# GQA attention: grouping of the PV products, staging of the transposed probabilities, and the bank for the affinity transposes

A Trainium2 kernel in Tile, reviewed for correctness before it was run.

## The reference

~~~python
import math
import jax, jax.numpy as jnp
from jax import lax
import numpy as np
D_MODEL = 1024
BATCH = 1
SEQ = 512
DEPTH = 1
GRID_W = 64
HEAD_DIM = 64
NA_HEADS = 8
NA_KH_MAX = 8
NA_KW = 16
NA_QBLK = 16
NA_BAND = 2 * NA_KW
NA_W = NA_HEADS * HEAD_DIM
GQA_HEADS = 8
GQA_KV_HEADS = 2
GQA_QBLK = 128
ROPE_THETA = 10000.0
GQA_Q_W = GQA_HEADS * HEAD_DIM
GQA_KV_W = GQA_KV_HEADS * HEAD_DIM
MEM_TOKENS = 256
MEM_HEADS = 4
MEM_HEAD_DIM = 128
MEM_W = MEM_HEADS * MEM_HEAD_DIM
N_BRANCH = 3
BRANCH_WIDTH = 512
GATE_W = N_BRANCH * D_MODEL
IN_W = 3 * NA_W + GQA_Q_W + 2 * GQA_KV_W + MEM_W + GATE_W
N_EXPERTS = 16
EC_CAPACITY_FACTOR = 2
D_FF_EXPERT = 1024
LN_EPS = 1e-5
RMS_EPS = 1e-6
DN_ALPHA = (2 * DEPTH) ** 0.25
DN_BETA = (8 * DEPTH) ** -0.25
NEG_INF = -1e30
kernel_name = "hybrid_natten_gqa_mem_ec_moe_deepnorm"
def _split_points():
    sizes = (NA_W, NA_W, NA_W, GQA_Q_W, GQA_KV_W, GQA_KV_W, MEM_W)
    return tuple(int(v) for v in np.cumsum(sizes))
def layer_norm(x, g, b):
    xf = x.astype(jnp.float32)
    mu = jnp.mean(xf, axis=-1, keepdims=True)
    var = jnp.mean(jnp.square(xf - mu), axis=-1, keepdims=True)
    return ((xf - mu) * lax.rsqrt(var + LN_EPS) * g.astype(jnp.float32) + b.astype(jnp.float32)).astype(x.dtype)
def rms_norm(x, g):
    xf = x.astype(jnp.float32)
    ms = jnp.mean(jnp.square(xf), axis=-1, keepdims=True)
    return (xf * lax.rsqrt(ms + RMS_EPS) * g.astype(jnp.float32)).astype(x.dtype)
def axial_rope_tables(seq_len):
    t = jnp.arange(seq_len)
    row = (t // GRID_W).astype(jnp.float32)
    col = (t % GRID_W).astype(jnp.float32)
    half = HEAD_DIM // 2
    inv = ROPE_THETA ** (-jnp.arange(0, half, 2, dtype=jnp.float32) / half)
    ang = jnp.concatenate([row[:, None] * inv, col[:, None] * inv], axis=-1)
    return jnp.cos(ang), jnp.sin(ang)
def apply_rope(x, cos, sin):
    xf = x.astype(jnp.float32)
    x1, x2 = xf[..., 0::2], xf[..., 1::2]
    c, s = cos[None, :, None, :], sin[None, :, None, :]
    out = jnp.stack([x1 * c - x2 * s, x1 * s + x2 * c], axis=-1).reshape(x.shape)
    return out.astype(x.dtype)
def neighbourhood_attention(q, k, v, rpb):
    S, H, dh = q.shape
    rows = S // GRID_W
    kh = min(NA_KH_MAX, rows)
    ncb = GRID_W // NA_QBLK
    qg = q.reshape(rows, ncb, NA_QBLK, H, dh)
    kg = k.reshape(rows, GRID_W, H, dh)
    vg = v.reshape(rows, GRID_W, H, dh)
    r = jnp.arange(rows)
    row_start = jnp.clip(r - kh // 2, 0, rows - kh)
    key_rows = row_start[:, None] + jnp.arange(kh)
    cb = jnp.arange(ncb)
    band_start = jnp.clip(cb * NA_QBLK - NA_KW // 2, 0, GRID_W - NA_BAND)
    key_cols = band_start[:, None] + jnp.arange(NA_BAND)
    ri = key_rows[:, None, :, None]
    ci = key_cols[None, :, None, :]
    k_blk = kg[ri, ci]
    v_blk = vg[ri, ci]
    qcol = cb[:, None] * NA_QBLK + jnp.arange(NA_QBLK)
    col_start = jnp.clip(qcol - NA_KW // 2, 0, GRID_W - NA_KW)
    kc = key_cols[:, None, :]
    in_win = (kc >= col_start[:, :, None]) & (kc < col_start[:, :, None] + NA_KW)
    dr = key_rows - r[:, None]
    dc = jnp.clip(kc - qcol[:, :, None] + NA_KW - 1, 0, 2 * NA_KW - 2)
    bias = rpb[:, (dr + NA_KH_MAX - 1)[:, None, None, :, None], dc[None, :, :, None, :]]
    scores = jnp.einsum('rcqhd,rckwhd->hrcqkw', qg, k_blk,
                        preferred_element_type=jnp.float32) * (1.0 / math.sqrt(dh))
    scores = jnp.where(in_win[None, None, :, :, None, :], scores + bias.astype(jnp.float32), NEG_INF)
    p = jax.nn.softmax(scores, axis=(-2, -1))
    out = jnp.einsum('hrcqkw,rckwhd->rcqhd', p.astype(v.dtype), v_blk)
    return out.reshape(S, H * dh)
def gqa_attention(q, k, v, q_gain, k_gain, cos, sin):
    q = apply_rope(rms_norm(q, q_gain), cos, sin)
    k = apply_rope(rms_norm(k, k_gain), cos, sin)
    B, S, Hq, dh = q.shape
    hkv = k.shape[2]
    grp = Hq // hkv
    nblk = S // GQA_QBLK
    qb = q.reshape(B, nblk, GQA_QBLK, hkv, grp, dh).transpose(1, 0, 3, 4, 2, 5)
    scale = 1.0 / math.sqrt(dh)
    def block(qi):
        s = jnp.einsum('bkgqd,bskd->bkgqs', qi, k, preferred_element_type=jnp.float32) * scale
        p = jax.nn.softmax(s, axis=-1)
        return jnp.einsum('bkgqs,bskd->bqkgd', p.astype(v.dtype), v)
    out = lax.map(block, qb)
    return out.transpose(1, 0, 2, 3, 4, 5).reshape(B, S, Hq * dh)
def memory_attention(q, mk, mv):
    B, S, H, dm = q.shape
    s = jnp.einsum('bshd,bmhd->bhsm', q, mk, preferred_element_type=jnp.float32) * (1.0 / math.sqrt(dm))
    p = jax.nn.softmax(s, axis=-1)
    return jnp.einsum('bhsm,bmhd->bshd', p.astype(mv.dtype), mv).reshape(B, S, H * dm)
def expert_choice_ffn(x, w_router, w_gate_up, w_down):
    B, T, D = x.shape
    cap = EC_CAPACITY_FACTOR * T // N_EXPERTS
    logits = jnp.einsum('btd,de->bte', x, w_router, preferred_element_type=jnp.float32)
    aff = jax.nn.softmax(logits, axis=-1)
    gate, idx = lax.top_k(jnp.swapaxes(aff, 1, 2), cap)
    bidx = jnp.arange(B)[:, None, None]
    xs = x[bidx, idx]
    h = jnp.einsum('becd,edf->becf', xs, w_gate_up)
    hg, hu = jnp.split(h, 2, axis=-1)
    ye = jnp.einsum('becf,efd->becd', jax.nn.silu(hg) * hu, w_down)
    ye = ye * gate[..., None].astype(ye.dtype)
    return jnp.zeros_like(x).at[bidx, idx].add(ye)
def setup_inputs(seed: int = 0) -> dict:
    key = jax.random.key(seed)
    ks = jax.random.split(key, 20)
    def nrm(k, shape, scale):
        return jax.random.normal(k, shape, jnp.float32) * scale
    return {
        "x": nrm(ks[0], (BATCH, SEQ, D_MODEL), 1.0),
        "mem": nrm(ks[1], (BATCH, MEM_TOKENS, D_MODEL), 1.0),
        "w_in": nrm(ks[2], (DEPTH, D_MODEL, IN_W), D_MODEL ** -0.5),
        "b_gate": nrm(ks[3], (DEPTH, GATE_W), 0.1),
        "na_rpb": nrm(ks[4], (DEPTH, NA_HEADS, 2 * NA_KH_MAX - 1, 2 * NA_KW - 1), 0.05),
        "gqa_q_gain": 1.0 + nrm(ks[5], (DEPTH, HEAD_DIM), 0.1),
        "gqa_k_gain": 1.0 + nrm(ks[6], (DEPTH, HEAD_DIM), 0.1),
        "w_mem_kv": nrm(ks[7], (DEPTH, D_MODEL, 2 * MEM_W), D_MODEL ** -0.5),
        "w_branch": nrm(ks[8], (DEPTH, N_BRANCH, BRANCH_WIDTH, D_MODEL), BRANCH_WIDTH ** -0.5),
        "w_out": nrm(ks[9], (DEPTH, D_MODEL, D_MODEL), D_MODEL ** -0.5 * DN_BETA),
        "ln1_g": 1.0 + nrm(ks[10], (DEPTH, D_MODEL), 0.1),
        "ln1_b": nrm(ks[11], (DEPTH, D_MODEL), 0.02),
        "w_router": nrm(ks[12], (DEPTH, D_MODEL, N_EXPERTS), D_MODEL ** -0.5),
        "w_gate_up": nrm(ks[13], (DEPTH, N_EXPERTS, D_MODEL, 2 * D_FF_EXPERT), D_MODEL ** -0.5),
        "w_down": nrm(ks[14], (DEPTH, N_EXPERTS, D_FF_EXPERT, D_MODEL), D_FF_EXPERT ** -0.5 * DN_BETA),
        "ln2_g": 1.0 + nrm(ks[15], (DEPTH, D_MODEL), 0.1),
        "ln2_b": nrm(ks[16], (DEPTH, D_MODEL), 0.02),
    }
def reference(x, mem, w_in, b_gate, na_rpb, gqa_q_gain, gqa_k_gain, w_mem_kv, w_branch, w_out,
              ln1_g, ln1_b, w_router, w_gate_up, w_down, ln2_g, ln2_b):
    B, S, D = x.shape
    M = mem.shape[1]
    cos, sin = axial_rope_tables(S)
    for l in range(DEPTH):
        z = jnp.einsum('bsd,df->bsf', x, w_in[l])
        q_na, k_na, v_na, q_g, k_g, v_g, q_m, gate_logits = jnp.split(z, _split_points(), axis=-1)
        rpb = na_rpb[l]
        y_na = lax.map(lambda qkv: neighbourhood_attention(qkv[0], qkv[1], qkv[2], rpb),
                       (q_na.reshape(B, S, NA_HEADS, HEAD_DIM),
                        k_na.reshape(B, S, NA_HEADS, HEAD_DIM),
                        v_na.reshape(B, S, NA_HEADS, HEAD_DIM)))
        y_gqa = gqa_attention(q_g.reshape(B, S, GQA_HEADS, HEAD_DIM),
                              k_g.reshape(B, S, GQA_KV_HEADS, HEAD_DIM),
                              v_g.reshape(B, S, GQA_KV_HEADS, HEAD_DIM),
                              gqa_q_gain[l], gqa_k_gain[l], cos, sin)
        mkv = jnp.einsum('bmd,df->bmf', mem, w_mem_kv[l])
        mk, mv = jnp.split(mkv, 2, axis=-1)
        y_mem = memory_attention(q_m.reshape(B, S, MEM_HEADS, MEM_HEAD_DIM),
                                 mk.reshape(B, M, MEM_HEADS, MEM_HEAD_DIM),
                                 mv.reshape(B, M, MEM_HEADS, MEM_HEAD_DIM))
        branches = jnp.stack([y_na, y_gqa, y_mem], axis=2)
        proj = jnp.einsum('bsgk,gkd->bsgd', branches, w_branch[l])
        gates = jax.nn.sigmoid(gate_logits + b_gate[l]).reshape(B, S, N_BRANCH, D)
        merged = jnp.sum(gates * proj, axis=2)
        mix = jnp.einsum('bsd,de->bse', merged, w_out[l])
        x = layer_norm(DN_ALPHA * x + mix, ln1_g[l], ln1_b[l])
        ffn = expert_choice_ffn(x, w_router[l], w_gate_up[l], w_down[l])
        x = layer_norm(DN_ALPHA * x + ffn, ln2_g[l], ln2_b[l])
    return x
_drawn_inputs = setup_inputs
def setup_inputs(seed=0):
    import zlib
    import numpy as np
    out = dict(_drawn_inputs(seed))
    spreads = {}
    factors = {'b_gate': 8.0,
     'na_rpb': 26.693,
     'gqa_q_gain': 8.0,
     'gqa_k_gain': 8.0,
     'ln1_b': 2.799,
     'ln2_b': 2.869}
    for name, (base, spread) in spreads.items():
        noise = np.random.default_rng([zlib.crc32(name.encode()), seed]).standard_normal(out[name].shape)
        drawn = base * np.exp(spread * noise) if base else spread * noise
        out[name] = __import__('jax').numpy.asarray(drawn.astype(out[name].dtype))
    for name, factor in factors.items():
        out[name] = (out[name] * factor).astype(out[name].dtype)
    return out
~~~

## The kernel before

This version passed the check below.

Parts that the change does not touch are left out, as marked.

~~~python
import math
from contextlib import ExitStack
import concourse.bass as bass
import concourse.tile as tile
from concourse import mybir
from concourse.masks import make_identity
from concourse._compat import with_exitstack
F32 = mybir.dt.float32
F32R = mybir.dt.float32r
F16 = mybir.dt.float16
I32 = mybir.dt.int32
AF = mybir.ActivationFunctionType
ALU = mybir.AluOpType
AX = mybir.AxisListType
PSUM = bass.MemoryType.PSUM
P = 128
D = 1024
S = 512
KD = 8
NT = 4
NEXP = 16
CAP = 64
DN_ALPHA = 2.0 ** 0.25
LN_EPS = 1e-5
RMS_EPS = 1e-6
NEG = -1e30
RSQRT_SEED = float(0x5F3759DF)
RSQRT_SEED_NEG = float(0x5F3759DF - (1 << 30) - (1 << 22))
N_UNITS = 74
RING = ("E0", "A2", "A3", "A0", "A1", "B0", "B1", "A8", "P", "PT", "A4", "raw", "G0a", "G0b", "G1a", "N", "X", "lo", "A7", "G1b", "Ma",
        "Mb", "VS", "bf")
ONCE = ("G1a", "G1b", "lo")
LEAVE = {"VS": 9, "bf": 9, "Mb": 11}
LAST_ROWS = "Mb"
PAIRED = {"X": ("lo2", "hi3"), "N": ("hiB", "hm")}
N_EARLY = 12
HOMES = {30: "E0", 31: "A5", 32: "A6", 33: "bf", N_UNITS - 1: "A7"}
X_SCALE = 1024.0
A_SCALE = 16384.0
@with_exitstack
def layer_kernel(ctx: ExitStack, tc: tile.TileContext, xt, xn, first0, wu, bgate, rpb, gains, wrt,
                 lnp, lnt, wgu, wdn, csn, nmask, tri, iota, out, dbg=None):
    nc = tc.nc
    dbg = dbg or {}
    def dump(name, ap):
        if name in dbg:
            nc.sync.dma_start(dbg[name], ap)
    cp = ctx.enter_context(tc.tile_pool(name="cp", bufs=1))
    rp = ctx.enter_context(tc.tile_pool(name="rp", bufs=1))
    sp = ctx.enter_context(tc.tile_pool(name="sp", bufs=4))
    ps = ctx.enter_context(tc.tile_pool(name="ps", bufs=1, space=PSUM))
    ctx.enter_context(tc.manual_schedule())
    def R(tag, shape, name, dt=F32, bufs=None):
        return rp.tile(shape, dt, name=name, tag=tag, bufs=bufs)
    PS_BUFS = {"mm": 3, "S0": 1, "S1": 1, "T0": 1, "T1": 1, "Y": 1}
# ... lines 56 to 69 left out
    def PB(tag, name, shape=(P, 512), ix=None):
# ... lines 71 to 75 left out
        return ps.tile(list(shape), F32, name=name, tag=tag, bufs=PS_BUFS[tag])
    def small(shape, name, dt=F32, bufs=2):
        return sp.tile(shape, dt, name=name, tag=name, bufs=bufs)
# ... lines 79 to 101 left out
    twins = {}
    def twin(tag, dt=F32):
        if tag not in twins:
            twins[tag] = [R(tag, [P, 2, 1024], f"{tag}_twin", dt), 0]
# ... lines 106 to 110 left out
    class Stream:
        AHEAD_DMA = 2
# ... lines 113 to 118 left out
        def _dma(self):
# ... lines 120 to 124 left out
            else:
                t = twin("raw")
            nc.sync.dma_start(t, wu[i])
            self.raw[i] = t
# ... lines 129 to 156 left out
    def lo_tile(i):
        if i % 3 == 2:
            return R("lo2", [P, 1024], f"wlo{i}", F32R)
        return twin("lo", F32R)
    after = {}
    ws = Stream()
# ... lines 163 to 193 left out
    ident = cp.tile([P, P], F32, name="ident")
# ... lines 195 to 202 left out
    gain_t = consts[:, 256:384].rearrange("p (a d) -> p a d", a=2)
    nc.sync.dma_start(gain_t, bass.AP(tensor=gains.tensor, offset=gains.offset, ap=[[0, P], [64, 2], [1, 64]]))
    nc.gpsimd.tensor_scalar(gain_t[:, 0], gain_t[:, 0], 0.125, None, op0=ALU.mult)
    mask_t = consts[:, 384:480].rearrange("p (a d) -> p a d", a=3)
# ... lines 207 to 210 left out
    iota_t = cp.tile([P, CAP + 48], F32, name="iota_t")[:, :CAP]
    nc.sync.dma_start(iota_t, iota)
    lnT = cp.tile([P, 5, KD], F32, name="lnT")
    nc.sync.dma_start(lnT[:, :2], lnt)
    gT = cp.tile([P, KD], F32, name="gT")
# ... lines 216 to 246 left out
    ST = {}
    def g_mem():
        ST["A5"] = R("A5", [P, 2, 1024], "mkzs")
        ST["A6"] = R("A6", [P, 2, 1024], "mvzs")
        mk = R("bf", [P, 2, 4, 256], "mkT", F32R)
        mv = ST["A6"][:, 0].rearrange("p (m f) -> p m f", m=2)
        qm = [R(t, [P, 4, S], f"qmT{t}", F32R) for t in ("A2", "Ma")]
# ... lines 254 to 433 left out
            if pre:
                yield from pre(jp)
    def g_na_qk(hp):
        if hp == 0:
            ST["nqk"] = R("A0", [P, 4, S], "nqk", F32R)
            ST["nklo"] = R("A1", [P, 2, S], "nklo", F32R)
        st, klo = ST["nqk"], ST["nklo"]
        for i in range(2):
            u, = ws.take()
            ws.prefetch()
            acc = PB("mm", f"nqk{hp}{i}")
            t_unit(acc, u, xh, xl)
            yield
            for h in range(2):
                hb = 64 * h
                lb = 64 - hb
                src = acc[hb:hb + 64]
                if i == 0:
                    q = st[:, h]
                    nc.scalar.activation(q[hb:hb + 64], src, AF.Copy, scale=0.125)
                    nc.vector.scalar_tensor_tensor(q[lb:lb + 64], src, 0.125, q[hb:hb + 64].bitcast(F32),
                                                   op0=ALU.mult, op1=ALU.subtract)
                else:
                    k = st[:, 2 + h]
                    nc.scalar.copy(k[hb:hb + 64], src)
                    nc.scalar.copy(k[lb:lb + 64], src)
                    for o in (hb, lb):
                        nc.vector.tensor_tensor(klo[o:o + 64, h], src, k[o:o + 64].bitcast(F32), op=ALU.subtract)
    def g_na_gates():
        sg = [R("A4", [P, 4, S], "sg0"), R("A7", [P, 4, S], "sg1")]
        ST["sg"] = sg
        for j in range(8):
            ev = gate_piece(0, j, sg[j // 4][:, j % 4])
            yield
            ev()
    def recip_norm(pt, sm, heads):
        rc = small([P, 2], "rc")
        nc.vector.reciprocal(rc, sm)
        for h in range(2):
            nc.vector.tensor_scalar(heads(h), heads(h), rc[:, h:h + 1], None, op0=ALU.mult)
    class MemUnit:
        GROUP = 1
        def __init__(self, hp, m):
            self.hp, self.m = hp, m
        def S(self):
            self.s = PB("S", f"ms{self.hp}{self.m}", (P, 2, 256))
            for h in range(2):
                hh = 2 * self.hp + h
                qh, ql = (t[:, hh, self.m * P:(self.m + 1) * P] for t in ST["qmT"])
                kh, kl = (ST["mkT"][:, i, hh] for i in range(2))
                nc.tensor.matmul(self.s[:, h], qh, kh, start=True, stop=False)
                nc.tensor.matmul(self.s[:, h], qh, kl, start=False, stop=False)
                nc.tensor.matmul(self.s[:, h], ql, kh, start=False, stop=True)
        def soft(self):
            self.p = twin("P")[:, :512].rearrange("p (h c) -> p h c", h=2)
            nm = small([P, 2], "nm")
            self.sm = small([P, 2], "sm")
            nc.vector.tensor_reduce(nm, self.s, axis=AX.X, op=ALU.max, negate=True)
            for h in range(2):
                nc.scalar.activation(self.p[:, h], self.s[:, h], AF.Exp, bias=nm[:, h:h + 1],
                                     accum_out=self.sm[:, h:h + 1])
        def norm(self):
            recip_norm(self.p, self.sm, lambda h: self.p[:, h])
        def T(self):
            self.t = PB("T", f"mt{self.hp}{self.m}", (P, 4, P))
            for i in range(4):
                nc.tensor.transpose(self.t[:, i], self.p[:, i // 2, (i % 2) * P:(i % 2 + 1) * P], ident)
        def tev(self):
            self.pt = twin("PT")[:, :512].rearrange("p (k c) -> p k c", k=4)
            nc.vector.tensor_copy(self.pt, self.t)
        def PV(self, _):
            self.y = PB("Y", f"my{self.hp}{self.m}", (P, 2, P))
            for h in range(2):
                hh = 2 * self.hp + h
                for kc in range(2):
                    nc.tensor.matmul(self.y[:, h], ST["mv"][:, kc, hh * P:(hh + 1) * P], self.pt[:, 2 * h + kc],
                                     start=(kc == 0), stop=(kc == 1))
        def yev(self, _):
            yh, yl = ST["y2"]
            d = (slice(None), slice(2 * self.hp, 2 * self.hp + 2), slice(self.m * P, (self.m + 1) * P))
            hi_lo(yh[d], yl[d], self.y)
    class GqaUnit:
        GROUP = 2
        def __init__(self, hp, m):
            self.hp, self.m = hp, m
        def S(self):
            self.s = []
            for h in range(2):
                g = self.hp // 2
                tok = slice(self.m * P, (self.m + 1) * P)
                q = ST["qs"][g][:, 2 * (self.hp % 2) + h, tok]
                s = PB("S", f"gs{self.hp}{self.m}{h}")
                nc.tensor.matmul(s, q, ST["khh"][:, g], start=True, stop=False)
                nc.tensor.matmul(s, q, ST["klo"][:, g], start=False, stop=True)
                self.s.append(s)
        def soft(self):
            self.p = twin("P").rearrange("p (h c) -> p h c", h=2)
            self.sm = small([P, 2], "sm")
            nm = small([P, 2], "nm")
            for h in range(2):
                nc.vector.tensor_reduce(nm[:, h:h + 1], self.s[h], axis=AX.X, op=ALU.max, negate=True)
                nc.scalar.activation(self.p[:, h], self.s[h], AF.Exp, bias=nm[:, h:h + 1],
                                     accum_out=self.sm[:, h:h + 1])
        def norm(self):
            recip_norm(self.p, self.sm, lambda h: self.p[:, h])
        def T(self):
            self.t = []
            for h in range(2):
                t = PB("T", f"gt{self.hp}{self.m}{h}", (P, 4, P))
                for kc in range(4):
                    nc.tensor.transpose(t[:, kc], self.p[:, h, kc * P:(kc + 1) * P], ident)
                self.t.append(t)
        def tev(self):
            self.pt = twin("PT").rearrange("p (h k c) -> p h k c", h=2, k=4)
            nc.vector.tensor_copy(self.pt[:, 0], self.t[0])
            nc.scalar.copy(self.pt[:, 1], self.t[1])
        def PV(self, group):
            self.y = PB("Y", f"gy{self.hp}{self.m}")
            kvh = self.hp // 2
            for j, u in enumerate(group):
                for kc in range(4):
                    for h in range(2):
                        nc.tensor.matmul(self.y[h * 64:h * 64 + 64, j * P:(j + 1) * P],
                                         ST["vg"][:, kc, kvh * 64:kvh * 64 + 64], u.pt[:, h, kc],
                                         start=(kc == 0), stop=(kc == 3))
        def yev(self, group):
            yh, yl = ST["y1"]
            n = len(group) * P
            d = (slice(None), self.hp, slice(self.m * P, self.m * P + n))
            hi_lo(yh[d], yl[d], self.y[:, :n])
    def na_bias(hp):
        bf = R("bf", [P, 2, 8, 48], f"bf{hp}")
        for bq in range(2):
            for c in range(8):
                p0 = bq * 64 + c
                nc.sync.dma_start(bf[p0:p0 + 57:8], bass.AP(
                    tensor=rpb.tensor, offset=rpb.offset + 2 * hp * 8 * 63 + 15 - 8 * bq - c,
                    ap=[[64 * 63, 8], [63, 16], [1, 48]]))
        bm = R("A8" if hp % 2 == 0 else "B1", [P, 2, 3, 256], f"bm{hp}")
        for ty in range(3):
            for h in range(2):
                nc.gpsimd.tensor_tensor(
                    bm[:, h, ty].rearrange("p (b r c) -> p r b c", b=4, r=8),
                    bf[:, h, :, 16 - 8 * ty:48 - 8 * ty].rearrange("p r (b c) -> p r b c", b=4),
                    mask_t[:, ty, None, :].to_broadcast([P, 8, 32]).rearrange("p r (b c) -> p r b c", b=4),
                    op=ALU.add)
        ST[f"bm{hp}"] = bm
    class NaUnit:
        BLK = (0, 1, 3, 4)
        GROUP = 2
        def __init__(self, hp, cp2):
            self.hp, self.cp2 = hp, cp2
            self.id = f"{hp}{cp2}"
        def S(self):
            self.s = [PB("S", f"ns{self.id}{h}", (P, 2, 256)) for h in range(2)]
            for i in range(2):
                cb = 2 * self.cp2 + i
                k0 = self.BLK[cb] * 64
                q = [ST["nqk"][:, h, cb * P:(cb + 1) * P] for h in range(2)]
                for h in range(2):
                    nc.tensor.matmul(self.s[h][:, i], q[h], ST["nqk"][:, 2 + h, k0:k0 + 256], start=True, stop=False)
                for h in range(2):
                    nc.tensor.matmul(self.s[h][:, i], q[h], ST["nklo"][:, h, k0:k0 + 256], start=False, stop=True)
        def soft(self):
            self.p = twin("P").rearrange("p (h i c) -> p h i c", h=2, i=2)
            nm = small([P, 2, 2], "nm4")
            self.sm = small([P, 2, 2], "sm4")
            bm = ST[f"bm{self.hp}"]
            for h in range(2):
                nc.vector.tensor_tensor(self.p[:, h], self.s[h], bm[:, h, self.cp2:self.cp2 + 2], op=ALU.add)
                nc.vector.tensor_reduce(nm[:, h], self.p[:, h], axis=AX.X, op=ALU.max, negate=True)
                for i in range(2):
                    nc.scalar.activation(self.p[:, h, i], self.p[:, h, i], AF.Exp, bias=nm[:, h, i:i + 1],
                                         accum_out=self.sm[:, h, i:i + 1])
        def norm(self):
            rc = small([P, 2, 2], "rc4")
            nc.vector.reciprocal(rc, self.sm)
            for h in range(2):
                for i in range(2):
                    nc.vector.tensor_scalar(self.p[:, h, i], self.p[:, h, i], rc[:, h, i:i + 1], None, op0=ALU.mult)
        def T(self):
            self.t = [PB("T", f"nt{self.id}{h}", (P, 4, P)) for h in range(2)]
            for h in range(2):
                for i in range(2):
                    for kc in range(2):
                        nc.tensor.transpose(self.t[h][:, 2 * i + kc], self.p[:, h, i, kc * P:(kc + 1) * P], ident)
        def tev(self):
            self.pt = twin("PT").rearrange("p (h k c) -> p h k c", h=2, k=4)
            nc.vector.tensor_copy(self.pt[:, 0], self.t[0])
            nc.scalar.copy(self.pt[:, 1], self.t[1])
        def PV(self, group):
            self.y = PB("Y", f"ny{self.id}", (P, 4, P))
            for u in group:
                u.products(self.y[:, 2 * (u.cp2 - self.cp2):])
        def products(self, y):
            for i in range(2):
                cb = 2 * self.cp2 + i
                for kc in range(2):
# ... lines 632 to 635 left out
                    for h in range(2):
                        hh = 2 * self.hp + h
                        nc.tensor.matmul(y[h * 64:h * 64 + 64, i], vt[:, hh * 64:hh * 64 + 64],
                                         self.pt[:, h, 2 * i + kc], start=(kc == 0), stop=(kc == 1))
        def yev(self, group):
            yh, yl = ST["y0"]
# ... lines 642 to 644 left out
    class Attn:
# ... lines 646 to 651 left out
        def step(self):
            u = self.units.pop(0) if self.units else None
            a, b = self.last, self.ready
            if u is None and a is None and not b:
                return False
            if b and len(b) < b[0].GROUP and (u or a):
                b = []
            if u:
                u.S()
            if b and b[0].GROUP > 1:
                b[0].PV(b)
            if a:
                a.T()
            if b and b[0].GROUP == 1:
                b[0].PV(b)
            if u:
                u.soft()
            if a:
                a.tev()
            if u:
                u.norm()
            if b:
                b[0].yev(b)
                self.ready = []
            if a:
                self.ready = self.ready + [a]
            self.last = u
            return True
        def drain(self):
            while self.step():
                pass
    at = Attn()
    def run(gen, every=0.0, delay=0):
        acc = -every * delay
        for _ in gen:
            acc += every
            while acc >= 1.0:
                acc -= 1.0
                at.step()
            if bg:
                bg.pop(0)()
    class Ring:
        def __init__(self):
            self.order = []
            for e in range(NEXP):
                lead = {NEXP - 2: 3, NEXP - 1: 1}.get(e, 4)
                self.order += [("gu", e, k) for k in range(lead)]
                if e:
                    self.order += [("dn", e - 1, k) for k in range(4)]
                self.order += [("gu", e, k) for k in range(lead, KD)]
            self.order += [("dn", NEXP - 1, k) for k in range(4)]
            self.free = list(RING)
            self.n = 0
            self.t = {}
            self.tag = {}
            self.leave = {t: self.order.index(("gu", e, 0)) for t, e in LEAVE.items()}
        def load(self):
            i = self.n
            kind, e, k = key = self.order[i]
            tag = self.tag[key] = self.free.pop(0)
            if kind == "gu":
                src = wgu[e, k * P:(k + 1) * P, :].rearrange("p (j n) -> p j n", j=2)
            else:
                src = wdn[e, k].rearrange("p (j n) -> p j n", j=2)
            if tag in PAIRED:
                t = [R(g, [P, D], f"{kind}{e}_{k}_{j}") for j, g in enumerate(PAIRED[tag])]
            else:
                full = R(tag, [P, 2, D], f"{kind}{e}_{k}")
                t = [full[:, j] for j in range(2)]
            if tag in PAIRED or i == len(self.order) - 1:
                for j in range(2):
                    nc.sync.dma_start(t[j], src[:, j])
            else:
                nc.sync.dma_start(full, src)
            self.t[key] = t
            self.n += 1
        def upto(self, n):
            while self.free and self.n < min(n, len(self.order)):
                self.load()
        def more(self, limit):
            self.upto(min(limit, self.n + 1))
        def get(self, *key):
            return self.t.pop(key)
        def done(self, *key):
            tag = self.tag.pop(key)
            if tag not in ONCE and not (tag in LEAVE and self.order.index(key) >= self.leave[tag]):
                self.free.append(tag)
            self.upto(len(self.order))
    ring = Ring()
    for i in range(7):
        after[N_UNITS - 14 + i] = [lambda: ring.more(7)]
    run(g_mem())
    ST["y2"] = (R("A0", [P, 4, S], "ymh", F32R), R("A1", [P, 4, S], "yml", F32R))
    at.add([MemUnit(hp, m) for hp in range(2) for m in range(NT)])
    run(g_gqa(), 0.85)
    at.drain()
    dump("ymh", ST["y2"][0].bitcast(F32))
    ST["y1"] = (R("A2", [P, 4, S], "ygh", F32R), R("A3", [P, 4, S], "ygl", F32R))
    at.add([GqaUnit(hp, m) for hp in range(4) for m in range(NT)])
    run(g_branch(2, True), 1.0, 4)
    run(g_na_v(), 1.0)
    at.drain()
    na_bias(0)
    run(g_na_qk(0))
    at.add([NaUnit(0, i) for i in range(2)])
    dump("vg", ST["vg"]); dump("v_na", ST["v_na"])
    dump("ygh", ST["y1"][0].bitcast(F32))
    ST["y0"] = (R("A5", [P, 4, S], "ynh", F32R), R("A6", [P, 4, S], "ynl", F32R))
    def between(jp):
        while at.units:
            at.step()
        if jp < 3:
            na_bias(jp + 1)
            yield from g_na_qk(jp + 1)
            at.add([NaUnit(jp + 1, i) for i in range(2)])
    run(g_branch(1, False, between), 0.5)
    rt = R("bf", [P, 32, 64], "rt")
    aff, pos = (cp.tile([P, NT, NEXP], F32, name=n) for n in ("aff", "pos"))
    wr_t = rt[:, 12:14].rearrange("p a (k e) -> p (a k) e", e=NEXP)
    nc.sync.dma_start(wr_t, wrt)
    lnr = rt[:32, 14:16].rearrange("p a b -> p (a b)")
    nc.sync.dma_start(lnr, lnp.rearrange("a (j n) -> (a j) n", n=P))
    top = rt[:48, 16]
    msk = rt[:, 18].bitcast(F16).rearrange("p (m a e) -> p m a e", m=NT, a=2)
    ones_h = rt[:, 19].bitcast(F16)
    id32 = cp.tile([64, 32], F32R, name="id32")
    lnhl = cp.tile([64, P], F32R, name="lnhl")
    def ln_split():
        for i in (0, 32):
            nc.scalar.copy(id32[i:i + 32], ident[i:i + 32, i:i + 32])
        hi_lo(lnhl[0:32], lnhl[32:64], lnr)
    cnt = rt[:, 2:4].rearrange("p a (m e) -> p m a e", m=NT)
    st_all = rt[:, 5:7].rearrange("p a b -> p (a b)")[:, :96].rearrange("p (m q s) -> p m q s", m=NT, q=4)
    ones_f = rt[:, 7:9].rearrange("p a b -> p (a b)")
    nc.gpsimd.memset(ones_f, 1.0)
    lgA = rt[:, 9].rearrange("p (m e) -> p m e", m=NT)
    rb = rt[:, 10][:, :NEXP]
    wsum = rt[:, 10][:, NEXP:3 * NEXP].rearrange("p (a e) -> p a e", a=2)
    nc.gpsimd.memset(ones_h, 1.0)
    wg_t = rt[:, 2:4].rearrange("p a (k e) -> p (a k) e", e=NEXP)
    wb_t = rt[:, 0:2].rearrange("p a (k e) -> p (a k) e", e=NEXP)
    wg_g = rt[:, 27:31].rearrange("p a b -> p (a b)").rearrange("p (k e) -> p k e", e=32)
    nc.gpsimd.memset(wg_g, 0.0)
    fold = rt[:, 31, :NEXP]
    wps = []
    def router_scale():
        nc.vector.tensor_reduce(fold, ident.rearrange("p (j e) -> p e j", e=32)[:, :NEXP], axis=AX.X, op=ALU.add)
        for i, w in enumerate((wg_t, wb_t)):
            nc.vector.tensor_tensor(w, wr_t, lnT[:, i, :, None].to_broadcast([P, KD, NEXP]), op=ALU.mult)
            nc.vector.tensor_reduce(wsum[:, i], w.rearrange("p k e -> p e k"), axis=AX.X, op=ALU.add)
    def router_sums():
        wps.append(PB("mm", "wps")[:, :2 * NEXP])
        nc.tensor.matmul(wps[0], ones_f, wsum.rearrange("p a e -> p (a e)"), start=True, stop=True)
    def router_centre():
        nc.vector.tensor_copy(rb, wps[0][:, NEXP:])
        nc.vector.scalar_tensor_tensor(wg_g[:, :, :NEXP], wps[0][:, None, :NEXP].to_broadcast([P, KD, NEXP]), -1.0 / D, wg_t,
                                       op0=ALU.mult, op1=ALU.add)
    bg.extend([lambda: None, router_scale, lambda: None, router_sums, router_centre, ln_split])
    run(g_na_gates(), 1.0)
    at.drain()
    dump("ynh", ST["y0"][0].bitcast(F32))
    dump("macc", ST["macc"])
    mhl = [R(t, [P, 2, KD, P], f"mhl{m}", F32R) for m, t in enumerate(("G0a", "G0b", "G1a", "G1b"))]
    macc = ST["macc"]
    def g_na_proj():
        for jp in range(4):
            u, = ws.take()
            ws.prefetch()
            for jj in range(2):
                j = 2 * jp + jj
                acc = proj_piece(u, jj, *ST["y0"], f"pr0{j}")
                yield
                tmp = R("tmp", [P, S], f"tm0{j}", bufs=2)
                nc.vector.scalar_tensor_tensor(tmp, ST["sg"][j // 4][:, j % 4], 1.0, acc, op0=ALU.add, op1=ALU.mult)
                nc.vector.tensor_tensor(tmp, tmp, macc[:, j], op=ALU.add)
                for m in range(NT):
                    nc.scalar.copy(mhl[m][:, 0, j], tmp[:, m * P:(m + 1) * P])
                    nc.gpsimd.tensor_tensor(mhl[m][:, 1, j], tmp[:, m * P:(m + 1) * P], mhl[m][:, 0, j].bitcast(F32),
                                            op=ALU.subtract)
    tri_t = R("VS", [P, NT, S], "tri_t", F16)
    nc.scalar.dma_start(tri_t, tri)
# ... lines 833 to 835 left out
        nc.sync.dma_start(X1[h], xn[:, 2 * h:2 * h + 2])
    def x1(m):
        return X1[m // 2][:, m % 2]
    for i, f in enumerate((lambda: load_x1(0), lambda: load_x1(1), lambda: ring.more(8), lambda: ring.more(9),
                           lambda: ring.more(10))):
        after[N_UNITS - 5 + i] = [f]
    run(g_na_proj())
    a01, a23 = (rt[:48, i:j].rearrange("p a b -> p (a b)") for i, j in ((22, 24), (24, 27)))
    nc.gpsimd.memset(a01, 0.0)
    nc.gpsimd.memset(a23, 0.0)
    XT, LG = {}, {}
    mvs = rt[:, 20, :2 * NT].rearrange("p (m a) -> p m a", m=NT)
    rs_h, rs_y, rs_a, nmx, sme, rce = (rt[:, 20, 8 * i:8 * i + NT] for i in range(1, 7))
    def r_transpose(m, k0, n=4):
        t = R("tmp", [P, n, P], f"x1T{m}{k0}", bufs=2)
        tp = PB("T", f"x1t{m}{k0}", (P, n, P))
        for j in range(n):
            k = k0 + j
            nc.tensor.transpose(tp[:, j], x1(m)[:, k * P:(k + 1) * P], ident)
            XT[m, k] = t[:, j]
        nc.scalar.copy(t, tp)
    lgt = R("t", [P, NT, P], "lgT")
    lgT = {(m, 0): lgt[:, m] for m in range(NT)}
    lgT.update({(m, 4): rt[:, r:r + 2].rearrange("p a b -> p (a b)") for m, r in enumerate((0, 2, 12))})
    def r_groups(m, k0):
        gp = PB("mm", f"lgt{m}{k0}")[:, :P]
        for j in range(4):
            nc.tensor.matmul(gp[32 * j:32 * j + 32], wg_g[:, k0 + j], XT.pop((m, k0 + j)), start=True, stop=True)
        nc.scalar.copy(lgT[m, k0], gp)
    def r_fold(m):
        LG[m] = PB("mm", f"lg{m}")
        for k0 in (0, 4):
            nc.tensor.matmul(LG[m][:, :NEXP], lgT[m, k0], fold, start=(k0 == 0), stop=(k0 == 4))
    def r_rest(m, k0, n):
        if k0 == 4:
            LG[m] = PB("mm", f"lg{m}")
            nc.tensor.matmul(LG[m][:, :NEXP], lgT[m, 0], fold, start=True, stop=False)
        for k in range(k0, k0 + n):
            nc.tensor.matmul(LG[m][:, :NEXP], XT.pop((m, k)), wg_g[:, k, :NEXP], start=False, stop=(k == 7))
    def wo_evac(m, acc, c0, n, q):
        x = x1(m)[:, c0:c0 + n]
        nc.vector.scalar_tensor_tensor(x, x, 2.0 * DN_ALPHA, acc[:, :n], op0=ALU.mult, op1=ALU.add)
        nc.vector.bn_stats(st_all[:, m, q], x)
    def row_scale(ms, nq):
        c = slice(ms[0], ms[-1] + 1)
        for m in ms:
            nc.vector.bn_aggr(mvs[:, m], st_all[:, m, :nq])
        yield
        hv, y, a = rs_h[:, c], rs_y[:, c], rs_a[:, c]
        nc.vector.tensor_scalar(hv, mvs[:, c, 1], 4.0 * LN_EPS, -0.5, op0=ALU.add, op1=ALU.mult)
        yield
        nc.vector.tensor_scalar(y.bitcast(I32), hv.bitcast(I32), -0.5, RSQRT_SEED_NEG, op0=ALU.mult, op1=ALU.add)
        yield
        for i in range(3):
            if len(ms) == 1:
                nc.vector.tensor_scalar(a, y, hv, y, op0=ALU.mult, op1=ALU.mult)
                yield
                nc.vector.tensor_scalar(y, a, 1.5, y, op0=ALU.add, op1=ALU.mult)
            else:
                nc.vector.tensor_tensor(a, y, y, op=ALU.mult)
                nc.vector.tensor_tensor(a, a, hv, op=ALU.mult)
                yield
                nc.vector.scalar_tensor_tensor(y, a, 1.5, y, op0=ALU.add, op1=ALU.mult)
            yield
    def affinity(ms):
        ex = {m: LG[m][:, NEXP:2 * NEXP] for m in ms}
        for m in ms:
            nc.vector.scalar_tensor_tensor(lgA[:, m], LG.pop(m)[:, :NEXP], rs_y[:, m:m + 1], rb, op0=ALU.mult,
                                           op1=ALU.add)
        c = slice(ms[0], ms[-1] + 1)
        nc.vector.tensor_reduce(nmx[:, c], lgA[:, c], axis=AX.X, op=ALU.max, negate=True)
        for m in ms:
            nc.scalar.activation(ex[m], lgA[:, m], AF.Exp, bias=nmx[:, m:m + 1], accum_out=sme[:, m:m + 1])
        yield
        nc.vector.reciprocal(rce[:, c], sme[:, c])
        for m in ms:
            nc.vector.scalar_tensor_tensor(aff[:, m], ex[m], rce[:, m:m + 1], ones_f[:, :NEXP], op0=ALU.mult, op1=ALU.mult)
        yield
    def r_back(m):
        if m == 3:
            nc.tensor.transpose(fresh[:NEXP, 64:], aff[:, m], ident)
            return
        ap = PB("T" if m == 2 else "Y", f"ap{m}")
        nc.tensor.transpose(ap[:NEXP, :P], aff[:, m], ident)
        nc.scalar.copy(fresh[32:32 + NEXP, 64:] if m == 2 else a01[32 * m:32 * m + NEXP], ap[:NEXP, :P])
    nb_t, r13 = rt[:, 21, :NT], rt[:, 21, 8:8 + NT]
    def norm_cols(ms):
        c = slice(ms[0], ms[-1] + 1)
        nc.gpsimd.tensor_scalar(r13[:, c], rs_y[:, c], X_SCALE, None, op0=ALU.mult)
        for m in ms:
            nc.gpsimd.tensor_scalar(nb_t[:, m:m + 1], mvs[:, m, 0:1], r13[:, m:m + 1], -1.0, op0=ALU.mult, op1=ALU.mult)
    def x1_norm(m):
        nc.scalar.activation(x1(m), x1(m), AF.Identity, bias=nb_t[:, m:m + 1], scale=r13[:, m:m + 1])
        nc.scalar.copy(XH[:, m], x1(m))
        for h in range(2):
            c = slice(h * 512, h * 512 + 512)
            nc.gpsimd.tensor_tensor(XL[:, m, c], x1(m)[:, c], XH[:, m, c], op=ALU.subtract)
    XH, XL = (R(t, [P, NT, D], f"x{t}", F16) for t in ("A5", "A6"))
    def wo_part(acc, m, u, kp, c, n, hooks={}):
        h, lo = (x.rearrange("p (k c) -> p k c", k=2) for x in u)
        for k in range(2):
            kk = 2 * kp + k
            hooks.get(kk, lambda: None)()
            nc.tensor.matmul(acc, mhl[m][:, 0, kk], h[:, k, c:c + n], start=(kk == 0), stop=False)
            nc.tensor.matmul(acc, mhl[m][:, 0, kk], lo[:, k, c:c + n], start=False, stop=False)
            nc.tensor.matmul(acc, mhl[m][:, 1, kk], h[:, k, c:c + n], start=False, stop=(kk == KD - 1))
    accs = [PB(("mm", "mm", "mm", "Y")[m], f"wo{m}") for m in range(NT)]
    for kp in range(4):
        u, = ws.take()
        ws.prefetch(2)
        for m in range(NT):
            wo_part(accs[m], m, u, kp, 0, 512)
            if kp == 3:
                wo_evac(m, accs[m], 0, 512, 0)
                if m == 3:
                    r_groups(0, 0)
                    r_groups(1, 0)
                if m:
                    r_transpose(m - 1, 0)
    us = ws.take(2)
    ws.prefetch(2)
    us += ws.take(2)
    ring.upto(N_EARLY + 3)
    def w_rest(m, c, n, q, hooks={}):
        acc = PB("S", f"woc{m}{c}")
        for kp in range(4):
            wo_part(acc[:, :n], m, us[kp], kp, c, n, hooks)
        wo_evac(m, acc, 512 + c, n, q)
    def rounds(src, lead, dst, back):
        for r in range(8):
            win = src[:, lead - 8 * (r + 1) if lead else 0:]
            b = 56 - 8 * r if back else 8 * r
            t = fresh[:, b:b + 8] if back and r == 0 else dst[:, b:b + 8]
            old = fresh[:, 56:] if lead and r == 0 else win
            nc.vector.max(out=t, in_=old)
            yield
            if r < 7:
                nc.vector.match_replace(out=win, in_to_replace=t, in_values=old, imm_value=-1.0)
                yield
    def steps(*gens):
        for g in gens:
            next(g, None)
    def all_of(g):
        for _ in g:
            pass
    def keep_warm(n, bank="T"):
        warm2 = PB(bank, "warm2")
        for _ in range(n):
            nc.tensor.matmul(warm2[:, :P], ident, ident, start=True, stop=True)
    w_rest(0, 0, 512, 1, {2: lambda: r_transpose(3, 0), 5: then(lambda: r_groups(2, 0), lambda: r_groups(3, 0))})
    w_rest(1, 0, 512, 1, {2: lambda: r_transpose(0, 4)})
    all_of(row_scale((0, 1), 2))
    norm_cols((0, 1))
    w_rest(2, 0, 512, 1, {1: lambda: r_transpose(1, 4), 3: then(lambda: r_groups(0, 4), lambda: r_groups(1, 4)),
                          4: then(lambda: r_fold(0), lambda: r_fold(1), lambda: all_of(affinity((0, 1))))})
    fresh = None
    s2 = row_scale((2,), 2)
    seg = rounds(a01, 0, a23[:, 0:64], True)
    def sort_first():
        nonlocal fresh
        fresh = PB("Y", "fresh")[:48, :192]
        nc.scalar.copy(fresh, a23)
        for _ in range(8):
            steps(s2, seg)
        steps(seg, seg)
# ... lines 1001 to 1053 left out
    aff3 = cp.tile([P, NT, NEXP, 3], F16, name="aff3")
    id16 = cp.tile([P, P], F16, name="id16")
    nc.scalar.copy(id16, ident)
    dump("pos", pos)
    OH, XS, GW = {}, {}, {}
    E = NEXP - 1
# ... lines 1060 to 1110 left out
    GU, HT, YP = {}, {}, {}
# ... lines 1112 to 1178 left out
    GT = {}
# ... lines 1180 to 1186 left out
    ACC = {}
# ... lines 1188 to 1229 left out
    HALVES = [(slice(o * 64, o * 64 + 64), slice(o * 512, o * 512 + 512)) for o in range(2)]
    def last_tables():
        row, tab = (R(t, [P, 2, D], n) for t, n in zip(("VS", "bf"), ("ln2row", "last")))
        ST.update(g2=row[:, 0], b2=row[:, 1], gB=tab[:, 0, :512], bB=tab[:, 0, 512:], junk=tab[:, 1, :512],
                  pair=tab[:, 1, 512:640], diff=tab[:, 1, 640:768],
# ... lines 1235 to 1325 left out
    def last_rows(h, hT):
# ... lines 1327 to 1348 left out
        nc.gpsimd.indirect_dma_start(out.rearrange("p m (h n) -> (p m h) n", h=2),
                                     bass.IndirectOffsetOnAxis(ap=ST["rowat"], axis=0), x, None,
                                     bounds_check=2 * S - 1, oob_is_err=False)
    onehot(0)
# ... lines 1353 to 1514 left out
_ORDER = ("xt", "xn", "first0", "wu", "bgate", "rpb", "gains", "wrt", "lnp", "lnt", "wgu", "wdn", "csn", "nmask", "tri", "iota")
def kernel(**inputs):
# ... lines 1517 to 1522 left out
    for name in _ORDER:
        a = np.ascontiguousarray(prep[name])
        arrays[f"in_{name}"] = a
        args.append(nc.dram_tensor(f"in_{name}", a.shape, mybir.dt.from_np(a.dtype), kind="ExternalInput").ap())
    args.append(nc.dram_tensor("out_0", (128, 4, 1024), F32, kind="ExternalOutput").ap())
# ... lines 1528 to 1533 left out
~~~

## The change

The GQA units now collect all four token blocks of a head pair before the PV products, so each head pair fills one whole 512-column PSUM bank and is evacuated once instead of twice. Four transposed probability blocks must then be alive together, so blocks 0 and 1 stay in the `PT` twin and blocks 2 and 3 go to a second two-slot tile under the tag `bf`, which the memory keys have left. In the router, the affinity transpose of block 1 moves from the single `Y` bank to the `T` banks, so it need not wait for block 0's evacuation.

~~~diff
--- before.py
+++ after.py
@@ -512,9 +512,9 @@
             yh, yl = ST["y2"]
             d = (slice(None), slice(2 * self.hp, 2 * self.hp + 2), slice(self.m * P, (self.m + 1) * P))
             hi_lo(yh[d], yl[d], self.y)
     class GqaUnit:
-        GROUP = 2
+        GROUP = 4
         def __init__(self, hp, m):
             self.hp, self.m = hp, m
         def S(self):
             self.s = []
@@ -543,9 +543,10 @@
                 for kc in range(4):
                     nc.tensor.transpose(t[:, kc], self.p[:, h, kc * P:(kc + 1) * P], ident)
                 self.t.append(t)
         def tev(self):
-            self.pt = twin("PT").rearrange("p (h k c) -> p h k c", h=2, k=4)
+            pt = ST["pt"][self.m - 2] if self.m > 1 else twin("PT")
+            self.pt = pt.rearrange("p (h k c) -> p h k c", h=2, k=4)
             nc.vector.tensor_copy(self.pt[:, 0], self.t[0])
             nc.scalar.copy(self.pt[:, 1], self.t[1])
         def PV(self, group):
             self.y = PB("Y", f"gy{self.hp}{self.m}")
@@ -746,8 +747,10 @@
     run(g_gqa(), 0.85)
     at.drain()
     dump("ymh", ST["y2"][0].bitcast(F32))
     ST["y1"] = (R("A2", [P, 4, S], "ygh", F32R), R("A3", [P, 4, S], "ygl", F32R))
+    more_pt = R("bf", [P, 2, 1024], "more_pt")
+    ST["pt"] = [more_pt[:, i] for i in range(2)]
     at.add([GqaUnit(hp, m) for hp in range(4) for m in range(NT)])
     run(g_branch(2, True), 1.0, 4)
     run(g_na_v(), 1.0)
     at.drain()
@@ -914,9 +917,9 @@
     def r_back(m):
         if m == 3:
             nc.tensor.transpose(fresh[:NEXP, 64:], aff[:, m], ident)
             return
-        ap = PB("T" if m == 2 else "Y", f"ap{m}")
+        ap = PB("T" if m else "Y", f"ap{m}")
         nc.tensor.transpose(ap[:NEXP, :P], aff[:, m], ident)
         nc.scalar.copy(fresh[32:32 + NEXP, 64:] if m == 2 else a01[32 * m:32 * m + NEXP], ap[:NEXP, :P])
     nb_t, r13 = rt[:, 21, :NT], rt[:, 21, 8:8 + NT]
     def norm_cols(ms):
~~~

## The check

The check is the build for the chip, then a run in the instruction-level simulator with its race detector on. The run must end, and the outputs must be finite and agree with the reference within bounds. The ways it can end:

A. it passes
B. a data race: two accesses to the same memory (SBUF, PSUM or DRAM) that nothing orders, a PSUM bank conflict among them
C. a semaphore race: a wait that different increments can meet, or an increment or clear that is not ordered with a wait and can change what the wait sees
D. deadlock or hang: instructions wait on each other for ever, whether the build finds the cycle, the simulator stops, or the run times out
E. NaN or inf turns up in an output or on the way
F. wrong values: finite, but they differ from the reference by more than the check allows
G. a read of memory that was never written or still holds another tile's data, or an access out of bounds
H. the build refuses the kernel: no space, an operand or instruction that the hardware rules do not allow, or a check of the builder such as low-precision accumulation
I. the chip stops the program with an error

## The review, before the run

**Life of `bf` (highest risk).** The pool is `bufs=1`, and `R("bf", …)` passes no `bufs`, so the tag has one slot. A new tile's first write waits until every access to the previous tile has finished.

The users in code order, up to `bf0`, are:
- `mkT` in `g_mem`, last read by the memory units and drained before the change point.
- The new `more_pt`.
- The `HOMES` entry `33: "bf"`.
- `bf0` in `na_bias(0)`, after the GQA `at.drain()`.

Unit 33 can be placed by counting units. `g_mem` takes 8 + 4 = 12 and `g_gqa` takes 2 + 2 + 2 = 6. `g_branch(2)` takes 8 gate and 4 projection units, which reaches 30. Units 30 to 33 are therefore the four `v_na` weight units of `g_na_v`. The rest (8 `nqk`, 12, 8, 4, 8) closes the sum at `N_UNITS = 74`. Part of `_dma` is left out, but its visible `else: t = twin("raw")` fits units in `HOMES` being loaded into the home tag.

**When `more_pt` is still needed.** Number the GQA units n = 0..15. `step()` issues S of n in step n+1 and `tev` in step n+2. The PV of head pair g comes in step 4g+6.

`run(g_branch(2, True), 1.0, 4)` has about 16 yields (two gates and two projections per `jp`, inferred) and a delay of 4, so 12 steps are done when it ends. Still to come are the `more_pt` writes of n = 11, 14 and 15 in steps 13, 16 and 17, and the PV reads in steps 14 and 18. All of them fall inside `run(g_na_v(), 1.0)` or the following `at.drain()`.

Unit 33's load must be issued no later than the V products that consume it, and `AHEAD_DMA = 2` pulls it earlier still. Its first write to `bf` waits for the release of `more_pt`, which waits for PV in step 18. Under `tc.manual_schedule()` each engine keeps code order. The V matmuls needing unit 33 stand on TensorE before that PV, and the split of unit 33 probably stands before the late `tev` copies.

The cycle is: load of 33 → release of `more_pt` → last GQA PV → V matmuls earlier on TensorE → load of 33. No wait breaks it, and a shift of a few yields does not either, because the GQA drain stands after `g_na_v`. Before the change `bf` was empty from the last memory unit until unit 33, so no cycle existed.

**Grouping in `step()`.** Safe. Four units of one `hp` gather in `ready`. PV is issued before the next unit's `tev` in the same step, so PT half 0 is overwritten only after its reader. The last group runs with `u` and `a` both `None`.

**PT slots.** Safe. Blocks m = 0, 1 take two twin calls per head pair, so the alternation stays even. Blocks 2 and 3 index `ST["pt"][0..1]`.

**PSUM Y.** Safe. Four times 128 fp32 columns fill exactly one 2 KiB bank. As the Trainium skill's PSUM page says, a start flag clears bits per bank and written quadrant. The two heads sit on partitions 0–63 and 64–127, and each column block finishes before the next one starts.

**`yev`.** Safe. `n = 512` and `m = 0` cover all tokens of `yh[:, hp]`.

**Shapes and space.** Safe. `[P, 2, 1024]` F32 equals `mkT` and `rt` in bytes, so the slot does not grow.

**`r_back`.** `PB("T" if m else "Y", …)` changes the T0/T1 parity afterwards. The tile is evacuated at once by `nc.scalar.copy`, so this looks harmless. The later uses of T are partly hidden.

**Numerics.** The products and the order of accumulation over `kc` are unchanged.

Least trust: `more_pt = R("bf", [P, 2, 1024], "more_pt")` against `33: "bf"` in `HOMES`.

A 8%, B 2%, C 1%, D 82%, E 1%, F 1%, G 3%, H 2%, I 0%.

Forecast: D.

## The result

The version deadlocked.

~~~text
DeadlockException: Deadlock detected!
Tile whl33_2009 (needed by I-2010, InstTensorCopy from kernel.py::80) is waiting for a slot of tag 'bf' of pool 'rp' (bufs=1); all of that tag's slots are held by more_pt_1166.
If the tiles on a line above must be live at the same time, raise bufs= for their tag or give some of them another tag.
  line 1531, in kernel: with tile.TileContext(nc) as tc:
~~~

## The repair

A later version passed the same check. Against the failing version:

~~~diff
--- before.py
+++ after.py
@@ -28,19 +28,19 @@
 RSQRT_SEED_NEG = float(0x5F3759DF - (1 << 30) - (1 << 22))
 N_UNITS = 74
 RING = ("E0", "A2", "A3", "A0", "A1", "B0", "B1", "A8", "P", "PT", "A4", "raw", "G0a", "G0b", "G1a", "N", "X", "lo", "A7", "G1b", "Ma",
         "Mb", "VS", "bf")
 ONCE = ("G1a", "G1b", "lo")
 LEAVE = {"VS": 9, "bf": 9, "Mb": 11}
 LAST_ROWS = "Mb"
 PAIRED = {"X": ("lo2", "hi3"), "N": ("hiB", "hm")}
 N_EARLY = 12
-HOMES = {30: "E0", 31: "A5", 32: "A6", 33: "bf", N_UNITS - 1: "A7"}
+HOMES = {30: "E0", 31: "A5", 32: "A6", N_UNITS - 1: "A7"}
 X_SCALE = 1024.0
 A_SCALE = 16384.0
 @with_exitstack
 def layer_kernel(ctx: ExitStack, tc: tile.TileContext, xt, xn, first0, wu, bgate, rpb, gains, wrt,
                  lnp, lnt, wgu, wdn, csn, nmask, tri, iota, out, dbg=None):
     nc = tc.nc
     dbg = dbg or {}
     def dump(name, ap):
         if name in dbg:
~~~

## Why

**The fault.** Two tiles with overlapping lives share a tag with one slot. The change adds `more_pt = R("bf", [P, 2, 1024], "more_pt")`, while `HOMES` still holds `33: "bf"`. The pool is `tile_pool(name="rp", bufs=1)` and this call of `R` gives no `bufs`, as the message confirms with `(bufs=1)`.

**Holder and waiter in code order.** `more_pt` comes first. It is made before `run(g_branch(2, True), 1.0, 4)` and takes the slot at its first write, the `tev` of the first unit with `self.m > 1`.

`whl33` is a tile of unit 33 that the message finds on `bf`. By the unit count, units 30 to 33 are the four weight units of `g_na_v`. Its first write, the copy I-2010, is therefore issued no later than the V products that read it, before the `at.drain()` after `run(g_na_v(), 1.0)`.

`more_pt` is used to the end of the GQA units. With 16 units and `GROUP = 4`, unit 14 (m=2) is copied in step 16 and unit 15 (m=3) in step 17. The last PV, which reads both halves, is step 18. If `g_branch` yields 16 times, a delay of 4 leaves 12 steps done when it ends, so these uses fall in `g_na_v` or the drain.

**Who waits for whom.** The copy into `whl33` waits for `more_pt` to be released. The release needs the last `tev` copies and PV products. Under `tc.manual_schedule()` these stand behind work that needs `whl33`: the V matmuls on TensorE, or I-2010 itself if it shares an engine with those `tev` copies. Nothing in this circle can move first.

Before the change, `mkT` is the one tile that the printed code puts on `bf` ahead of unit 33. The memory units that read it were drained before the GQA units began.

**The repair.** It removes one entry, `33: "bf"`. Unit 33 is then no longer sent to `bf`, whose visible users become `mkT`, `more_pt`, the `na_bias` tiles and later ones. `na_bias(0)` stands after the drain, so its tile waits on a PV already issued ahead of it.

This cures the fault rather than silencing the check: no slot rule is relaxed, and the conflicting use is gone. The repaired version passed. Raising `bufs` for `bf`, as the message suggests, was not run.

**What the repair leaves alone.** `GROUP = 4`, the `tev` choice of buffer, the 512-column PV bank and `PB("T" if m else "Y", …)` all stay. `GROUP = 4` is why four transposed blocks must live together, so it created the need for `more_pt`. It is sound once `bf` is free. The `r_back` line has no part in this deadlock.

**Not settled.** `g_na_v`, most of `Stream` and the code at line 80 are left out. The evidence does not show which engine runs I-2010, which of the two edges closes the circle, at which step the copy was issued, or which tag unit 33 uses after the repair.

## On a chip

The build refuses the program, so this version never reaches a chip. If the same waits were issued there, they could not be met and the kernel would hang: the Trainium skill's page on debugging hangs lists an unsatisfiable set of dependencies or semaphore waits as a cause. That is an inference; nothing shown ran it.

## The review in hindsight

The review was right. The deciding step was to list the users of `bf` in code order, find `33: "bf"` in `HOMES`, and count units until 30 to 33 fell inside `g_na_v`. The step count then put `more_pt`'s last PV at step 18, behind the V products.

One detail was wrong. The review wrote that the visible `else: t = twin("raw")` "fits units in `HOMES` being loaded into the home tag", and built the circle on "load of 33". The tool names `whl33_2009`, needed by an `InstTensorCopy`, so the waiter is an on-chip copy for unit 33 and not its DMA. The remark that `AHEAD_DMA = 2` pulls the load earlier is about the DMA, which is not the first write of this tile. The lines that would have shown this are left out.

Nothing shown contradicts the rest of the circle. The review also covered the copy in passing when it said that the split of unit 33 "probably stands before the late `tev` copies".

## What to carry to other kernels

When a change puts a new tile on a tag that looks free, list every other user of that tag, including those that reach it through a table such as `HOMES`, and place first write and last read of each in code order. With one slot and a fixed issue order, the older tile's last read must not stand behind work that needs the newer tile. A software pipeline makes a tile's life longer than its `add` call suggests, so count the steps to its last read.
